# A change to a kernel

A Trainium2 kernel in raw Bass. Each change is traced through the code before it is run; then its result is given, and at the end why.

## The inputs

From the reference program:

~~~python
D_MODEL = 1024
BATCH = 1
SEQ = 256
DEPTH = 2
N_A_LAYERS = DEPTH // 2
N_B_LAYERS = DEPTH - N_A_LAYERS
A_HEADS = 8
A_DK = 128
A_DV = 128
A_KEY_W = A_HEADS * A_DK
A_VAL_W = A_HEADS * A_DV
A_CONV_CH = 2 * A_KEY_W + A_VAL_W
A_IN_W = A_CONV_CH + A_VAL_W + 2 * A_HEADS
CONV_W = 4
CHUNK = 64
B_HEADS = 8
B_DH = 128
B_W = B_HEADS * B_DH
MOBA_BLOCK = 256
MOBA_TOPK = 3
Q_SUB = 32
N_BUCKETS = 32
MAX_DIST = 2048
EPS = 1e-6
N_MIXERS = 2
RET_HEADS = 4
RET_QK_DIM = D_MODEL // RET_HEADS
RET_V_DIM = 2 * D_MODEL // RET_HEADS
RET_QK_WIDTH = RET_HEADS * RET_QK_DIM
RET_WIDTH = RET_HEADS * RET_V_DIM
ROPE_BASE = 10000.0
ATT_HEADS = 16
ATT_HEAD_DIM = 2 * D_MODEL // ATT_HEADS
ATT_WIDTH = ATT_HEADS * ATT_HEAD_DIM
LEFT_CHUNKS = 8
BAND = (LEFT_CHUNKS + 1) * CHUNK
MAX_REL = 2 * CHUNK
N_RET_LAYERS = (DEPTH + 1) // 2
N_ATT_LAYERS = DEPTH // 2
_drawn_inputs = setup_inputs
def setup_inputs(seed=0):
    out = dict(first_inputs(seed))
    for name, value in second_inputs(seed + 1).items():
        if name != "x":
            out[name + "_2"] = value
    return out
def setup_inputs(seed=0):
    import zlib
    import numpy as np
    out = dict(_drawn_inputs(seed))
    spreads = {}
    factors = {'a_norm_g': 4.999,
     'a_out_norm_g': 8.0,
     'kv_norm_g': 8.0,
     'b_norm_g': 8.0,
     'rel_bias': 2.736,
     'final_norm_g': 4.723,
     'att_q_g_2': 7.877,
     'att_k_g_2': 7.725}
    for name, (base, spread) in spreads.items():
        noise = np.random.default_rng([zlib.crc32(name.encode()), seed]).standard_normal(out[name].shape)
        drawn = base * np.exp(spread * noise) if base else spread * noise
        out[name] = jnp.asarray(drawn.astype(out[name].dtype))
    for name, factor in factors.items():
        out[name] = (out[name] * factor).astype(out[name].dtype)
    return out
~~~

## The kernel

This version passes the check below. Parts that the changes do not touch are left out, as marked.

~~~python
import numpy as np
import concourse.bass as bass
from concourse import mybir
from contextlib import ExitStack
P = 128
S = 256
D = 1024
KT = D // P
HEADS = 8
DH = 128
EPS = 1e-6
F32 = mybir.dt.float32
# ... lines 13 to 28 left out
LEVELS = 7
N_CHUNKS = 112
RAW = 3
UNITS = 4
ADA_PAIRS = 24
JOB_OUT_A, JOB_B, JOB_OUT_B, JOB_C, JOB_OUT_C, JOB_D, JOB_OUT_D, N_JOBS = 16, 20, 36, 40, 64, 68, 100, 104
def chunks_of(job):
    if job < JOB_OUT_C:
        return [job]
    if job < JOB_D:
        return [JOB_OUT_C + 2 * (job - JOB_OUT_C) + h for h in range(2)]
    if job < JOB_OUT_D:
        return [job + 4]
    return [JOB_OUT_D + 4 + 2 * (job - JOB_OUT_D) + h for h in range(2)]
# ... lines 43 to 51 left out
def two_blocks(nc, x_in, wts, ada_w, cols_in, const_in, lmask_in, w_ab, rel_b, rel_d, dtab, pos, out,
               scr_b, scr_d):
    ctx = ExitStack()
    with ctx:
        def sb(name, shape, dt=F32):
            return ctx.enter_context(nc.sbuf_tensor(name, shape, dt))
        def sem(name):
            return ctx.enter_context(nc.semaphore(name))
        raw = sb("raw", [P, RAW, KT, 256])
        whi = sb("whi", [P, UNITS, 4, 256], F32R)
        wlo = sb("wlo", [P, UNITS, 4, 256], F32R)
        hhi = sb("hhi", [P, KT, S], F32R)
        hlo = sb("hlo", [P, KT, S], F32R)
# ... lines 65 to 67 left out
        ohi = sb("ohi", [P, 16, S], F32R)
        olo = sb("olo", [P, 16, S], F32R)
# ... lines 70 to 73 left out
        ones = sb("ones", [P, P])
# ... lines 75 to 78 left out
        mod = sb("mod", [P, 48])
# ... lines 80 to 86 left out
        def col(name, k=0):
            return cols[:, COLS[name] + k:COLS[name] + k + 1]
# ... lines 89 to 130 left out
        hf, xsq = A(6144, 8, S), A(8192, 8, S)
# ... lines 132 to 152 left out
        ps = [ctx.enter_context(nc.psum_tensor(f"ps{i}", [P, 512], F32)) for i in range(8)]
        pj = [ps[0], ps[1]]
        ssb = ps[2]
# ... lines 156 to 180 left out
        def v2(b, w=S):
            return b[:, :].rearrange("p (a b) -> p a b", b=w)
# ... lines 183 to 196 left out
        w_units_sem = sem("w_units")
        hi_ok_sem = sem("hi_ok")
        lo_ok_sem = sem("lo_ok")
        sq_ok_sem = sem("sq_ok")
        xsq_ok_sem = sem("xsq_ok")
        xsq_add_sem = sem("xsq_add")
# ... lines 203 to 205 left out
        m1_add_sem = sem("m1_add")
        ss_ok_sem = sem("ss_ok")
        ss_read_sem = sem("ss_read")
# ... lines 209 to 211 left out
        xg_hi_sem = sem("xg_hi")
        xg_lo_sem = sem("xg_lo")
        z0_scaled_sem = sem("z0_scaled")
        h_ok_sem = sem("h_ok")
# ... lines 216 to 272 left out
        bias_ok_sem = sem("bias_ok")
# ... lines 274 to 282 left out
        out_ok_sem = sem("out_ok")
# ... lines 284 to 287 left out
        boot_sem = sem("boot")
        tt_ok_sem = sem("tt_ok")
        ntm_zero_sem = sem("ntm_zero")
        ntm_ok_sem = sem("ntm_ok")
        tt_diag_sem = sem("tt_diag")
        u32_ok_sem = sem("u32_ok")
        mask_in_ok_sem = sem("mask_in_ok")
# ... lines 295 to 300 stand in the diff
        def _(sp):
            sp.dma_start(x[:, 0:4, :], x_in[:, 0:4, :]).then_inc(x_in_sem, 16)
            sp.dma_start(x[:, 4:8, :], x_in[:, 4:8, :]).then_inc(x_in_sem, 16)
            sp.dma_start(cols[:, :], cols_in).then_inc(cols_in_sem, 16)
            for c in range(N_CHUNKS):
                if c >= RAW:
                    sp.wait_ge(lo_ok_sem, max(2 * (c - RAW) + 2, 0))
                sp.dma_start(raw[:, c % RAW, :, :].rearrange("p a b -> p (a b)"), wts[laid_at(c)]).then_inc(raw_in[c % RAW], 16)
                if c == 0:
                    sp.dma_start(cst[:, :], const_in).then_inc(const_in_sem, 16)
                    sp.dma_start(A(6144, 8, 16), w_ab).then_inc(ab_in_sem, 16)
                    sp.dma_start(mask_in, lmask_in).then_inc(lmask_in_sem, 16)
                    sp.dma_start(A(8192, 8, parts=32), rel_b).then_inc(rel_in_sem, 16)
                for n in range(ADA_PAIRS):
                    if c == (ADA_AT[n - 1] + 3 if n else 8):
                        sp.wait_ge(ada_mul_sem, n)
                        sp.dma_start(ring[:, :, :, :].rearrange("p u a b -> p u (a b)"), ada_w[2 * n:2 * n + 2].rearrange("u p f -> p u f")).then_inc(ada_in_sem, 16)
                if c == 4:
# ... lines 319 to 329 stand in the diff
            pool.memset(epsc[:, 0:1], EPS).then_inc(ones_ok_sem, 1)
            pool.memset(epsc[:, 1:2], 1.0).then_inc(ones_ok_sem, 1)
            pool.memset(epsc[:, 2:3], 128 * EPS * EPS)
            pool.memset(epsc[:, 3:4], EPS * EPS).then_inc(ones_ok_sem, 1)
            pool.memset(fb[0:8, 256:512], NEG).then_inc(ones_ok_sem, 1)
            pool.memset(rt16[:, 3, :], 1.0).then_inc(ones_ok_sem, 1)
# ... lines 336 to 364 left out
            pool.tensor_scalar(ang, ang, col("inv_freq"), None, ALU.mult).then_inc(rope_in_sem, 1)
            pool.wait_ge(rope_in_sem, 2)
            pool.tensor_scalar(tr1, ang, float(1.0 / (2 * np.pi)), 12582912.0, ALU.mult, ALU.add).then_inc(rope_in_sem, 1)
            pool.wait_ge(rope_in_sem, 3)
            pool.tensor_scalar(tr1, tr1, 12582912.0, None, ALU.subtract).then_inc(rope_in_sem, 1)
# ... lines 370 to 373 left out
            for n, cc in enumerate((c1, c2, c3)):
                pool.wait_ge(rope_in_sem, 4 + 2 * n)
                pool.tensor_scalar(tr2, tr1, cc, None, ALU.mult).then_inc(rope_in_sem, 1)
                pool.wait_ge(rope_in_sem, 5 + 2 * n)
                pool.tensor_tensor(ang, ang, tr2, ALU.subtract).then_inc(rope_in_sem, 1)
# ... lines 379 to 381 left out
            pool.tensor_scalar(ang, ang, float(np.pi / 2), None, ALU.add).then_inc(rope_in_sem, 1)
            pool.wait_ge(rope_in_sem, 11)
            pool.tensor_scalar(tr2, ang, float(np.pi), -two_pi, ALU.is_gt, ALU.mult).then_inc(rope_in_sem, 1)
            pool.wait_ge(rope_in_sem, 12)
            pool.tensor_tensor(tr2, tr2, ang, ALU.add).then_inc(rope_in_sem, 1)
# ... lines 387 to 391 left out
            for a in range(0, P, 32):
                pool.dma_start(bias_b[a:a + 32, :, 0:256], bass.AP(scr_b.tensor, 127 - a, [[8 * 512 - 1, 32], [512, 8], [1, 256]])).then_inc(bias_ok_sem, 16)
                pool.dma_start(bias_b[a:a + 32, :, 256:384], bass.AP(scr_b.tensor, 255 - a, [[8 * 512 - 1, 32], [512, 8], [1, 128]])).then_inc(bias_ok_sem, 16)
# ... lines 395 to 397 left out
            pool.tensor_scalar(fd[:, 0:127], fd[:, 127:254], 0.0, fd[:, 127:128], ALU.mult, ALU.add).then_inc(fd_ok_sem, 1)
            pool.tensor_scalar(fd[:, 384:512], fd[:, 255:383], 0.0, fd[:, 383:384], ALU.mult, ALU.add).then_inc(fd_ok_sem, 1)
            pool.wait_ge(fd_ok_sem, 2)
            pool.dma_start(scr_d[0:32].rearrange("p h t -> h p t"), fd[:, :].unsqueeze(1).to_broadcast([16, 32, 512])).then_inc(scr_out_sem, 16)
            pool.wait_ge(scr_out_sem, 32)
# ... lines 403 to 411 stand in the diff
        def _(pe):
            own_ss = [0]
            def mm(o, l, r, start, stop, skip=True):
                return pe.matmul(o, l, r, start=start, stop=stop, skip_group_check=skip)
            def bank_empty(J):
                if J < 14:
                    pe.wait_ge(conv_ok_sem, max(J - 1, 0))
                else:
                    pe.wait_ge(bank_free[J % 2], max(J // 2 - 6, 0))
            def job(J, form, hi, lo, ready=None, split=None, at={}, heads=2, ready_sem=h_ok_sem):
                bank = v2(pj[J % 2])
                bank_empty(J)
                cs = chunks_of(J)
                for n, c in enumerate(cs):
                    for half in range(2):
                        unit = 2 * c + half
                        pe.wait_ge(lo_ok_sem, unit + 1)
                        for kk in range(4):
                            k = 4 * half + kk
                            kx = 8 * n + k
                            if kx in at:
                                at[kx]()
                            if split is not None and kx % heads == 0:
                                pe.wait_ge(o_split_sem, split + kx // heads + 1)
                            if ready is not None and n == 0:
                                pe.wait_ge(ready_sem, ready + k + 1)
                            for t in range(2):
                                w = slice(t * P, t * P + P)
                                for a, (ws, hs) in enumerate(((whi, hi), (whi, lo), (wlo, hi))):
                                    first = n == 0 and k == 0 and t == 0 and a == 0
                                    last = n == len(cs) - 1 and k == KT - 1 and a == 2
                                    if form == "T":
                                        m = mm(bank[:, t, :], ws[:, unit % UNITS, kk, w], hs[:, kx, :], first, last)
                                    else:
                                        m = mm(bank[:, t, :], hs[:, kx, w], ws[:, unit % UNITS, kk, :], first, last)
                        m.then_inc(w_units_sem, 1)
# ... lines 448 to 458 stand in the diff
                    m = mm(bank[:, u:u + 1], ada_sum[:, u, :], ones[:, 0:1], True, True)
                m.then_inc(ada_used_sem, 1)
            def ada_group(i):
                first = ADA_GROUPS[i][0]
                pe.wait_ge(ada_mul_sem, first + 4)
                pe.wait_ge(mod_ok_sem, first - 1)
                for u in range(8):
                    m = mm(ps[7][:, u:u + 1], ada_kept[:, u, :], ones[:, 0:1], True, True)
                m.then_inc(ada_used_sem, 4)
            def ada_after(J):
                for n in range(ADA_EARLY, ADA_PAIRS):
                    if n in ADA_GROUPS[0] or n in ADA_GROUPS[1]:
                        continue
                    if ADA_AT[n] == (J + 3 if J >= JOB_D else J):
                        if J >= JOB_D:
                            pe.wait_ge(pT_v_sem, 2 * (4 + (J - JOB_D) // 4))
                        pe.wait_ge(mod_ok_sem, n - 1)
                        ada(n)
# ... lines 477 to 481 left out
            sums(lambda t: xsq_a[:, 4 * (t // 2) + t % 2, :], 4, S, sq_ok_sem, lambda t: t // 2 + 1)
# ... lines 483 to 491 left out
            for i in range(4):
                job(2 * i, "T", hhi, hlo, ready=0 if i == 0 else None)
                if i == 0:
# ... lines 495 to 499 left out
                    mm(ps[4][0:8, 0:S], A(8192, 8, parts=32), onehot, True, True).then_inc(bias_ps_sem, 1)
# ... lines 501 to 508 left out
            def parts(J, s0, s1):
                for s in range(s0, s1):
                    unit = 2 * J + s // 4
                    if s == 0:
                        bank_empty(J)
                    if s % 4 == 0:
                        pe.wait_ge(lo_ok_sem, unit + 1)
# ... lines 516 to 519 left out
                    if s % 4 == 3:
                        m.then_inc(w_units_sem, 1)
# ... lines 522 to 529 left out
            def masked(p):
                pe.wait_ge(eg_ok_sem, p + 1)
                mm(ps[2 + 3 * (p % 2)][:, :], ident_r[:, :], causal_r[:, :].unsqueeze(1).to_broadcast([P, 4, P]), False, True).then_inc(mask_acc_sem, 1)
# ... lines 533 to 544 left out
            pe.wait_ge(ss_read_sem, 1)
# ... lines 546 to 593 left out
            for lv in range(1, LEVELS):
                J = 9 + lv
                last = lv == LEVELS - 1
# ... lines 597 to 675 left out
            def output_sums(p):
                pe.wait_ge(osq_ok_sem, p + 1)
                mm(taken(slot_of_sum(p))[:, :], ones[:, :], osq[:, 2 * (p % 2):2 * (p % 2) + 2, :], True, True).then_inc(os_ok_sem, 1)
# ... lines 679 to 684 left out
            def out_tiles(J, k0, k1, split):
                for k in range(k0, k1):
                    unit = 2 * J + k // 4
                    if k == 0:
                        bank_empty(J)
                    if k % 4 == 0:
                        pe.wait_ge(lo_ok_sem, unit + 1)
                    if k % 2 == 0:
                        pe.wait_ge(o_split_sem, split + k // 2 + 1)
                    for t in range(2):
                        for a, (ws, hs) in enumerate(((whi, ohi), (whi, olo), (wlo, ohi))):
                            m = mm(v2(pj[J % 2])[:, t, :], ws[:, unit % UNITS, k % 4, t * P:t * P + P], hs[:, k, :],
                                   k == 0 and t == 0 and a == 0, k == KT - 1 and a == 2)
                return m
            for k in range(0, KT, 2):
                m = out_tiles(JOB_OUT_A, k, k + 2, 0)
                if k == 0:
                    output_sums(2)
                if k == 2:
                    m.then_inc(w_units_sem, 1)
                if k == 6:
                    m.then_inc(w_units_sem, 2)
                m = out_tiles(JOB_OUT_A + 1, k, k + 2, 0)
                if k == 0:
# ... lines 709 to 719 stand in the diff
                mm(ssb[:, :], ones_r[:, :], sqh[:, 2 * k:2 * k + 2, :], True, False)
                mm(ssb[:, :], ones_r[:, :], sql[:, 2 * k:2 * k + 2, :], False, True).then_inc(ss_ok_sem, 1)
                own_ss[0] += 1
            def scores(i, soft0, q_ready):
                q_ready()
                pe.wait_ge(t_soft_sem, 2 * (soft0 + i))
                for hh in range(2):
                    mm(ps[3 + hh][:, 0:256], qn[:, hh, P:S], kn[:, hh, :], True, False)
                    m = mm(ps[3 + hh][:, 256:384], qn[:, hh, 0:P], kn[:, hh, 0:P], False, True)
                    m.then_inc(s_ok_sem, 1)
            def attend(J0, pairs, soft0, o0, h_q, h_kv, normed, ready, extra):
                def turn(i):
                    pe.wait_ge(p_soft_sem, soft0 + i + 1)
                    if soft0 == 0:
                        pe.wait_ge(ss_read_sem, own_ss[0])
# ... lines 735 to 742 left out
                def mix(i):
                    pe.wait_ge(pT_v_sem, 2 * (soft0 + i) + 2)
                    Jv = J0 + 4 * i + 3
                    pe.wait_ge(bank_free[Jv % 2], Jv // 2 - 5)
                    pe.wait_ge(o_split_sem, o0 + i)
                    for hh in range(2):
                        mm(ps[6][:, hh * S:hh * S + S], vs[:, 0, hh * P:hh * P + P], pt[:, hh, 0:256], hh == 0, False)
                        m = mm(ps[6][:, hh * S + P:hh * S + S], vs[:, 1, hh * P:hh * P + P], pt[:, hh, 256:384], False, hh == 1)
                    m.then_inc(o_ok_sem, 1)
                def banks_copied(J):
                    for b in range(2):
                        pe.wait_ge(bank_free[b], J // 2 + (2 if b == 0 else 1) - 6)
                for i in range(pairs):
                    J = J0 + 4 * i
                    h_1, h_2 = (h_kv, h_q) if normed else (h_q, h_kv)
# ... lines 758 to 764 stand in the diff
                    job(J + 1, "T", *h_1)
                    extra(J + 1)
                    if i:
                        turn(i - 1)
                    if normed:
                        head_sums(i, 0)
                    job(J + 2, "T", *h_2, ready=ready if i == 0 and not normed else None)
# ... lines 772 to 774 left out
                    if normed:
                        head_sums(i, 1)
                    job(J + 3, "S", *h_kv)
                    extra(J + 3)
                    if normed:
# ... lines 780 to 783 left out
            turn_last, mix_last = attend(JOB_B, 4, 0, 4, (hhi, hlo), (ohi[:, 8:16, :], olo[:, 8:16, :]), False, 8, ada_after)
            out_tiles(JOB_OUT_B, 0, 4, 4).then_inc(w_units_sem, 1)
            out_tiles(JOB_OUT_B, 4, 6, 4)
            turn_last()
            out_tiles(JOB_OUT_B + 1, 0, 2, 4)
            mix_last()
# ... lines 790 to 799 stand in the diff
                    pe.wait_ge(bank_free[Jv % 2], Jv // 2 - 5)
                pe.wait_ge(sd_ok_sem, h + 1)
                pe.wait_ge(o_split_sem, 8 + 2 * h)
                for t in range(4):
                    b = ps[3 + t // 2]
                    c0 = (t % 2) * S
                    mm(b[:, c0:c0 + S], vs[:, 0, t * P:t * P + P], sd[:, 0:256], t % 2 == 0, False)
                    m = mm(b[:, c0 + P:c0 + S], vs[:, 1, t * P:t * P + P], sd[:, 256:384], False, t % 2 == 1)
                m.then_inc(o_ok_sem, 1)
            def sums_c(h):
                if h < 3:
                    sums(lambda t: sq4[:, t, :], 2, S, o_add_sem, lambda t: h + 1)
                else:
                    sums(lambda t: sq4[:, t, :], 4, S, o_sq_sem, lambda t: h + 1)
            for h in range(4):
                J = JOB_C + 6 * h
                job(J, "T", hhi, hlo, ready=24 if h == 0 else None)
                ada_after(J)
                if h:
                    mix_c(h - 1)
                job(J + 1, "T", hhi, hlo)
                ada_after(J + 1)
                job(J + 2, "T", hhi, hlo)
# ... lines 823 to 836 stand in the diff
                ada_after(J + 4)
                job(J + 5, "S", hhi, hlo)
                ada_after(J + 5)
            mix_c(3)
# ... lines 841 to 858 stand in the diff
            def ln_exp_set():
                act.add_instruction(mybir.InstLoadActFuncSet(name=nc.get_next_instruction_name(), act_func_set_id=6, ins=[], outs=[]))
            def high(c, halves=range(2)):
                if c >= N_CHUNKS:
                    return
                for half in halves:
                    unit = 2 * c + half
                    act.wait_ge(raw_in[c % RAW], 16 * (c // RAW + 1))
                    act.wait_ge(w_units_sem, max(unit + 1 - UNITS, 0))
                    act.wait_ge(lo_ok_sem, max(unit + 1 - UNITS, 0))
                    act.activation(whi[:, unit % UNITS, :, :], raw[:, c % RAW, 4 * half:4 * half + 4, :], ACT.Copy).then_inc(hi_ok_sem, 1)
            def at_job(J):
                for c in chunks_of(J):
                    high(c + 1)
                act.wait_ge(w_units_sem, 2 * chunks_of(J)[-1] + 2)
            def bank(J):
                return v2(pj[J % 2])
            def bank_taken(e, J):
                e.wait_ge(bank_free[J % 2], J // 2 - 5)
            def rsqrt(dst, width, scale):
                ss_n[0] += 1
                act.wait_ge(ss_ok_sem, ss_n[0])
                act.activation(dst, ssb[:, 0:width] if len(dst.shape) == 2 else v2(ssb), ACT.Ln, scale=scale, bias=epsc[:, 0:1]).then_inc(ss_read_sem, 1)
                act.wait_ge(ss_read_sem, ss_n[0])
                act.activation(dst, dst, ACT.Exp, scale=-0.5).then_inc(rs_ok_sem, 1)
            def split_h(prep, src, dst, shift=None, tiles=range(KT)):
                for t in tiles:
                    act.wait_ge(hf_ok_sem, {0: 0, 3: 12, 4: 20}[prep] + t + 1)
                    if shift is None:
                        act.activation(dst[:, t, :], src[:, t, :], ACT.Copy).then_inc(hh_ok_sem, 1)
                    else:
                        act.activation(dst[:, t, :], src[:, t, :], ACT.Identity, bias=shift(t)).then_inc(hh_ok_sem, 1)
            def square_x(J0, gain=None):
                for n in range(4):
                    J = J0 + n
                    if J0 == JOB_OUT_C:
                        for c in chunks_of(J)[0 if n else 1:]:
                            high(c + 1)
# ... lines 897 to 903 stand in the diff
                            act.activation(hhi[:, t, :], x[:, t, :], ACT.Copy, scale=col("b_norm", t)).then_inc(xg_hi_sem, 1)
                    if gain is None:
                        act.activation(xsq[:, 2 * n:2 * n + 2, :], x[:, 2 * n:2 * n + 2, :], ACT.Square).then_inc(sq_ok_sem, 1)
                    else:
                        for t in (2 * n, 2 * n + 1):
                            m = act.activation(xsq[:, t, :], x[:, t, :], ACT.Square, scale=gain(t))
                        m.then_inc(sq_ok_sem, 1)
            ln_exp_set()
            act.wait_ge(x_in_sem, 32)
            for t in range(4):
                act.activation(xsq_a[:, 2 * t:2 * t + 2, :], x[:, 2 * t:2 * t + 2, :], ACT.Square).then_inc(xsq_ok_sem, 1)
# ... lines 915 to 918 left out
            act.activation(gq, cols[:, COLS["final_norm"]:COLS["final_norm"] + KT], ACT.Square).then_inc(gq_ok_sem, 1)
            act.wait_ge(cols_in_sem, 16)
            act.activation(sil[:, :], cols[:, COLS["cond"]:COLS["cond"] + KT], ACT.Silu).then_inc(sil_ok_sem, 1)
# ... lines 922 to 925 left out
            def first_tap(J):
                k, i = (1 - J % 2, J // 2) if J < 8 else (2, J - 8)
                act.wait_ge(w_units_sem, 2 * J + 2)
# ... lines 929 to 936 left out
            def key_square(i):
                act.wait_ge(silu_ok_sem, 2 * i + 1)
                act.wait_ge(ss_col_sem, max(i - 1, 0))
                act.activation(ksq[i % 2], kh[:, 2 * i:2 * i + 2, :], ACT.Square).then_inc(ksq_ok_sem, 1)
            for J in range(8):
# ... lines 942 to 947 left out
                if J == 1:
# ... lines 949 to 951 left out
                    act.activation(rt16[:, 1, :], rt16[:, 1, :], ACT.Exp, scale=-1.0).then_inc(rowsv_sem, 1)
# ... lines 953 to 957 left out
                    act.activation(gq, gq, ACT.Exp, scale=0.5).then_inc(gq_ok_sem, 1)
                    act.wait_ge(const_in_sem, 16)
                    act.activation(ident_r[:, :], ident, ACT.Copy).then_inc(const_r_sem, 1)
                    act.activation(causal_r[:, :], causal, ACT.Copy).then_inc(const_r_sem, 1)
                    act.activation(ones_r[:, :], ones[:, :], ACT.Copy).then_inc(const_r_sem, 1)
# ... lines 963 to 967 left out
            act.activation(hc[:, 4, :], hc[:, 2, :], ACT.Exp, scale=0.5).then_inc(ce_sem, 1)
            act.wait_ge(bcol_ok_sem, 1)
            act.activation(hc[:, 5, :], hc[:, 0, :], ACT.Exp).then_inc(ce_sem, 1)
            def state_decay(p):
                act.wait_ge(gb_ok_sem, p + 1)
                act.wait_ge(nt_ok_sem, max(p - 1, 0))
                act.activation(eg[p % 2], v2(ps[2 + 3 * (p % 2)])[:, :, P:S], ACT.Exp).then_inc(eg_ok_sem, 1)
# ... lines 975 to 1011 left out
            def gate_z(J):
                i = J - 12
                act.wait_ge(w_units_sem, 2 * J + 2)
                act.activation(zt[:, 2 * i:2 * i + 2, :], bank(J), ACT.Silu).then_inc(bank_free[J % 2], 1)
            for lv in range(1, LEVELS):
                J = 9 + lv
                high(J + 1, range(1))
                if lv == LEVELS - 1:
                    for g in range(4):
                        act.wait_ge(x_ok_sem, LEVELS - 2 + g + 1)
                        act.activation(xs[64:P, g, :], ps[2 + g][64:P, 0:256], ACT.Copy).then_inc(xc_ok_sem, 1)
                    for g in range(4):
                        b, free, n = slot(slot_of_level(lv, g))
                        act.wait_ge(tr_ok_sem, g + 1)
                        act.activation(uu[:, 4 * g:4 * g + 4, :], v2(b, P), ACT.Copy).then_inc(free, 1)
# ... lines 1027 to 1051 left out
                if lv >= 2:
                    for p in ((lv - 2,) if lv < 6 else ()):
                        act.activation(qsq[:, 2 * p:2 * p + 2, :], qh[:, 2 * p:2 * p + 2, :], ACT.Square, scale=0.128).then_inc(qsq_ok_sem, 1)
# ... lines 1055 to 1109 left out
                            act.activation(hhi[:, t, :], hf[:, t, :], ACT.Copy, scale=col("b_norm", t)).then_inc(hh_ok_sem, 1)
# ... lines 1111 to 1221 left out
        def _(dve):
# ... lines 1223 to 1227 left out
            def low(c, halves=range(2)):
                if c >= N_CHUNKS:
                    return
                low_only(c, halves)
                if c in ADA_AT[ADA_EARLY:]:
                    n = ADA_AT.index(c)
                    if ADA_EARLY < n < 20 and n - 1 not in ADA_GROUPS[0] and n - 1 not in ADA_GROUPS[1]:
                        take_mod(n - 1)
                    pair_sums(n)
            def low_only(c, halves=range(2)):
                for half in halves:
                    unit = 2 * c + half
# ... lines 1240 to 1245 left out
            def sums_done(J):
                dve.wait_ge(w_units_sem, 2 * chunks_of(J)[-1] + 2)
            def bank(J):
                return v2(pj[J % 2])
# ... lines 1250 to 1314 left out
            def take_group(i):
# ... lines 1316 to 1318 left out
                dve.tensor_tensor(mod[:, 2 * n:2 * n + 8], ps[7][:, 0:8], cols[:, a0:a0 + 8], ALU.add).then_inc(mod_ok_sem, 4)
            def take_mod(n, bank=ps[7], taken=mod_ok_sem):
                dve.wait_ge(ada_used_sem, n + 1)
                a0 = COLS["ada_b"] + 2 * n
                dve.tensor_tensor(mod[:, 2 * n:2 * n + 2], bank[:, 0:2], cols[:, a0:a0 + 2], ALU.add).then_inc(taken, 1)
# ... lines 1324 to 1327 left out
            for J in range(8):
                low(J + 1)
                conv(J)
                if J == 0:
# ... lines 1332 to 1334 left out
                    dve.scalar_tensor_tensor(out=rt16[:, 1, :], in0=rt16[:, 0, :], scalar=-1.0, in1=rt16[:, 0, :], op0=ALU.mult, op1=ALU.max).then_inc(rows_ok_sem, 1)
                    dve.wait_ge(bias_ps_sem, 1)
                    dve.tensor_copy(fb[0:8, 0:S], ps[4][0:8, 0:S]).then_inc(bias_sb_sem, 1)
                if J == 2:
# ... lines 1339 to 1344 left out
                    for c in range(2):
                        cs = slice(c * P, c * P + P)
# ... lines 1347 to 1358 left out
            dve.tensor_tensor(hc[:, 3, :], hc[:, 3, :], hc[:, 2, :], ALU.subtract).then_inc(bias_col_sem, 1)
            def pair_matrices(p):
# ... lines 1361 to 1368 left out
                dve.tensor_tensor(qkd[:, b4, :], v2(bq, P), ee[p % 2], ALU.mult).then_inc(nt_ok_sem, 1)
# ... lines 1370 to 1387 left out
            def take_rows(lv):
                dve.wait_ge(tp_ok_sem, lv)
                n = 1 << lv
                for i in range(4):
                    T = tt32[block_of(i), :, :].rearrange("p m c -> p (m c)").rearrange("p (a two b) -> p a two b", two=2, b=n)[:, :, 0, :]
# ... lines 1393 to 1430 left out
            for p in range(4):
                dve.wait_ge(st_ok_sem, p + 1)
                dve.tensor_copy(st[:, 2 * p:2 * p + 2, :], v2(ps[2 + p], P)[:, 2:4, :]).then_inc(stv_sem, 1)
# ... lines 1434 to 1442 left out
            def add_q(i):
# ... lines 1444 to 1446 left out
                dve.tensor_tensor(osq[:, p2, :], osq[:, p2, :], qsq[:, 2 * i:2 * i + 2, :], ALU.add).then_inc(osq_ok_sem, 1)
            add_q(0)
            add_q(1)
            for i in range(4):
# ... lines 1451 to 1456 left out
                own(dve.scalar_tensor_tensor(out=oof[:, :, :], in0=v2(ps[2 + i]), scalar=col("a_out"), in1=ors[:, p2, :], op0=ALU.mult, op1=ALU.mult))
                dve.wait_ge(dve_own_sem, steps[0])
                if i == 3:
                    dve.wait_ge(bank_free[1], 2)
                own(dve.tensor_tensor(oof[:, :, :], oof[:, :, :], zt[:, 2 * i:2 * i + 2, :], ALU.mult))
                if i == 0:
                    dve.wait_ge(scr_out_sem, 16)
                split_o(oof[:, :, :], 2 * i, 2).then_inc(o_split_sem, 1)
            def add_x(J0, gate=None, before_last=None):
                for n in range(4):
                    J = J0 + n
                    if n == 3 and before_last is not None:
# ... lines 1469 to 1475 stand in the diff
                        for c in chunks_of(J)[0 if n else 1:]:
                            low(c + 1)
                    elif n == 0:
# ... lines 1479 to 1505 stand in the diff
                        own_ts = dve.scalar_tensor_tensor(out=ts[:, hh, :], in0=ps[3 + hh][:, 0:384], scalar=DH ** -0.5, in1=bias[:, 2 * i + hh, :], op0=ALU.mult, op1=ALU.add)
                        own_ts.then_inc(t_soft_sem, 1)
                        dve.wait_ge(t_soft_sem, 2 * si + hh + 1)
                        for a, (c0, c1) in enumerate(((0, 256), (256, 384))):
                            m = dve.tensor_reduce(sm[:, 0, 2 * hh + a:2 * hh + a + 1], ts[:, hh, c0:c1], AX.X, ALU.max, negate=True)
                        m.then_inc(m_ok_sem, 1)
                def low_squares(i, k):
                    b = slice(2 * k, 2 * k + 2)
                    dve.wait_ge(qk_sq_sem, 4 + 2 * i + k + 1)
                    dve.tensor_tensor(sql[:, b, :], sqb[:, b, :], sqh[:, b, :].bitcast(F32), ALU.subtract).then_inc(sq_lo_sem, 1)
# ... lines 1516 to 1524 left out
                def finish(i):
                    dve.wait_ge(o_ok_sem, soft_o + i + 1)
                    dve.wait_ge(o_split_sem, (16 if normed else 4) + i)
                    Jz = J0 + 4 * i + (2 if normed else 1)
                    dve.wait_ge(bank_free[Jz % 2], Jz // 2 - 5)
# ... lines 1530 to 1532 left out
                for i in range(pairs):
# ... lines 1534 to 1548 left out
                    if normed:
                        next_rs()
                        dve.wait_ge(s_ok_sem, 2 * (soft0 + i))
                        dve.scalar_tensor_tensor(out=qn[:, :, :], in0=qraw[:, :, :], scalar=col("att_q"), in1=rsb[:, 0:2, :], op0=ALU.mult, op1=ALU.mult).then_inc(qk_ok_sem, 1)
                    lows(J + 3)
                    if normed:
                        next_rs()
                        dve.scalar_tensor_tensor(out=kn[:, :, :], in0=kraw[:, :, :], scalar=col("att_k"), in1=rsb[:, 2:4, :], op0=ALU.mult, op1=ALU.mult).then_inc(qk_ok_sem, 1)
# ... lines 1557 to 1565 left out
            def lo_of(prep, t, gain, hi, lo):
                dve.wait_ge(hh_ok_sem, 8 * prep + t + 1)
                dve.scalar_tensor_tensor(out=lo[:, t, :], in0=hf[:, t, :], scalar=col(gain, t), in1=hi[:, t, :].bitcast(F32), op0=ALU.mult, op1=ALU.subtract).then_inc(h_ok_sem, 1)
            kv_lo = lambda t: lo_of(1, t, "kv_norm", ohi[:, 8:16, :], olo[:, 8:16, :])
            for n in range(4):
                dve.tensor_tensor(hf[:, 2 * n:2 * n + 2, :], x[:, 2 * n:2 * n + 2, :], wide(rsb[:, 0, :], 2), ALU.mult).then_inc(hf_ok_sem, 1)
# ... lines 1572 to 1575 left out
            dve.tensor_tensor(qn[:, :, :], bank(JOB_B), wide(rsb[:, 0, :], 2), ALU.mult).then_inc(bank_free[JOB_B % 2], 1)
# ... lines 1577 to 1581 left out
            dve.tensor_tensor(zs[:, 0:2, :], bank(JOB_B + 1), wide(rsb[:, 0, :], 2), ALU.mult).then_inc(z0_scaled_sem, 1)
# ... lines 1583 to 1586 left out
            dve.wait_ge(bias_ok_sem, 128)
# ... lines 1588 to 1607 left out
            def finish_c(h, b):
                if b == 0:
                    next_rs()
                dve.wait_ge(o_split_sem, 8 + 2 * h + b)
                own(dve.tensor_tensor(of[:, :, :], v2(ps[3 + b]), wide(rsb[:, 0, :], 2), ALU.mult))
                dve.wait_ge(dve_own_sem, steps[0])
                for t in range(2):
                    k = 2 * b + t
                    own(dve.scalar_tensor_tensor(out=of[:, t, :], in0=of[:, t, :], scalar=col("ret_gn", 4 * h + k), in1=zs_c[:, 4 * (h % 2) + k, :], op0=ALU.mult, op1=ALU.mult))
                split_o(of[:, :, :], 4 * h + 2 * b, 2).then_inc(o_split_sem, 1)
            def add_squares(h):
                dve.wait_ge(o_sq_sem, h + 1)
                dve.tensor_tensor(sq4[:, 0:2, :], sq4[:, 0:2, :], sq4[:, 2:4, :], ALU.add).then_inc(o_add_sem, 1)
            for h in range(4):
                J = JOB_C + 6 * h
                for k, to in enumerate((qn, kn)):
# ... lines 1624 to 1632 left out
                    dve.tensor_tensor(rt2[:, :, :], bank(J + k), wide(sint, 2), ALU.mult).then_inc(bank_free[(J + k) % 2], 1)
                    dve.wait_ge(dve_own_sem, steps[0])
                    dve.wait_ge(bank_free[(J + k) % 2], (J + k) // 2 - 5)
                    dve.tensor_tensor(to[:, 0, :], rt1[:, 0, :], rt2[:, 1, :], ALU.subtract)
                    dve.tensor_tensor(to[:, 1, :], rt2[:, 0, :], rt1[:, 1, :], ALU.add).then_inc(rope_ok_sem, 1)
                if h == 0:
                    for n in range(2):
                        dve.wait_ge(m1_sq_sem, 4)
                        dve.wait_ge(m1_add_sem, n)
                        if n == 0:
                            dve.tensor_tensor(xsq[:, 4:8, :], xsq[:, 0:4, :], xsq[:, 4:8, :], ALU.add).then_inc(m1_add_sem, 1)
                        else:
                            dve.tensor_tensor(xsq[:, 6:8, :], xsq[:, 4:6, :], xsq[:, 6:8, :], ALU.add).then_inc(m1_add_sem, 1)
# ... lines 1646 to 1651 left out
                    final_x(4 * h - 4)
                    final_x(4 * h - 3)
                lows(J + 3)
                dve.wait_ge(sc_ok_sem, h + 1)
                dve.wait_ge(o_ok_sem, 8 + h)
                dve.tensor_tensor(sd, ps[5][:, 0:384], dmat[:, h, :], ALU.mult).then_inc(sd_ok_sem, 1)
# ... lines 1658 to 1665 stand in the diff
            finish_c(3, 1)
            dve.wait_ge(mod_ok_sem, 11)
            add_x(JOB_OUT_C, gate=16)
            take_group(1)
            dve.wait_ge(mod_ok_sem, 19)
            scaled_gain(1)
            dve.wait_ge(dve_own_sem, steps[0])
# ... lines 1673 to 1680 stand in the diff
def shape_tables():
    import math
    cst = np.zeros((P, N_CONST), np.float32)
    cst[:, C_IDENT:C_IDENT + P] = np.eye(P)
    j, i = np.arange(P)[:, None], np.arange(P)[None, :]
    cst[:, C_CAUSAL:C_CAUSAL + P] = np.where(i >= j, 0, NEG)
# ... lines 1687 to 1784 left out
~~~

## The check

Each version is built for the chip and then run in the instruction-level simulator with its race detector on. The run must end, and the outputs must be finite and agree with the reference within bounds. A version can fail by a data race, a semaphore race, a deadlock, NaN or inf, wrong values, a read of memory that it has not written, or a refusal by the build. The simulator fills memory that was never written with NaN and refuses most reads of bytes that still belong to an earlier tile.

## Change 1, to the kernel above

~~~diff
--- before.py
+++ after.py
@@ -295,6 +295,8 @@
         rowsv_sem = sem("rowsv")
         raw_in = [sem(f"raw_in{i}") for i in range(RAW)]
         ada_in_sem = sem("ada_in")
+        tile_done_sem = sem("tile_done")
+        x6_ok_sem = sem("x6_ok")
         bank_free = [sem(f"bank_free{i}") for i in range(2)]
         block = ctx.enter_context(nc.Block())
         @block.sync
@@ -319,11 +321,15 @@
                     sp.dma_start(posi[:, :], pos.partition_broadcast(P)).then_inc(pos_in_sem, 16)
                 if c == JOB_B + 2:
                     sp.dma_start(dmat[:, :, :], dtab).then_inc(dtab_in_sem, 16)
-            for n in range(4):
+            for n in range(3):
                 J = JOB_OUT_D + n
                 sp.wait_ge(bank_free[J % 2], J // 2 - 5)
                 sp.dma_start(out[:, 2 * n:2 * n + 2, :], x[:, 2 * n:2 * n + 2, :]).then_inc(out_ok_sem, 16)
-            sp.wait_ge(out_ok_sem, 64)
+            sp.wait_ge(x6_ok_sem, 4)
+            sp.dma_start(out[:, 6, :], x[:, 6, :]).then_inc(out_ok_sem, 16)
+            sp.wait_ge(bank_free[(N_JOBS - 1) % 2], (N_JOBS - 1) // 2 - 5)
+            sp.dma_start(out[:, 7, :], x[:, 7, :]).then_inc(out_ok_sem, 16)
+            sp.wait_ge(out_ok_sem, 80)
         @block.gpsimd
         def _(pool):
             pool.memset(ones[:, :], 1.0).then_inc(ones_ok_sem, 1)
@@ -403,9 +409,12 @@
             pool.wait_ge(o_split_sem, 16)
             bias_d = A(bias_at, 16, 384)
             for a in range(0, P, 32):
+                if a:
+                    pool.wait_ge(w_units_sem, 2 * (JOB_OUT_C + a // 16))
                 pool.dma_start(bias_d[a:a + 32, :, 0:256], bass.AP(scr_d.tensor, 127 - a, [[16 * 512 - 1, 32], [512, 16], [1, 256]])).then_inc(bias_ok_sem, 16)
                 pool.dma_start(bias_d[a:a + 32, :, 256:384], bass.AP(scr_d.tensor, 255 - a, [[16 * 512 - 1, 32], [512, 16], [1, 128]])).then_inc(bias_ok_sem, 16)
             pool.wait_ge(bias_ok_sem, 2 * 128)
+            pool.wait_ge(h_ok_sem, 40)
             pool.memset(bias_d[0:64, :, 192:256], NEG).then_inc(boot_sem, 1)
             pool.memset(bias_d[0:64, :, 320:384], NEG).then_inc(boot_sem, 1)
         @block.tensor
@@ -448,11 +457,40 @@
             def sums(src, n, width, cnt_sem, cnt):
                 pe.wait_ge(ss_read_sem, own_ss[0])
                 for t in range(n):
-                    if cnt_sem is not None:
-                        pe.wait_ge(cnt_sem, cnt(t))
+                    pe.wait_ge(cnt_sem, cnt(t))
                     m = mm(ssb[:, 0:width], ones[:, :], src(t), t == 0, t == n - 1)
                 m.then_inc(ss_ok_sem, 1)
                 own_ss[0] += 1
+            def x_sums_begin(n):
+                pe.wait_ge(ss_read_sem, own_ss[0])
+                pe.wait_ge(xsq_add_sem, 2 * n)
+                pe.wait_ge(sq_ok_sem, 5 * n + 1)
+                for t in (0, 1, 6):
+                    mm(ssb[:, 0:S], ones[:, :], xsq[:, t, :], t == 0, False)
+            def x_sums_end(n):
+                pe.wait_ge(sq_ok_sem, 5 * n + 2)
+                mm(ssb[:, 0:S], ones[:, :], xsq[:, 7, :], False, True).then_inc(ss_ok_sem, 1)
+                own_ss[0] += 1
+            def job_by_tiles(J, between=None):
+                banks = (pj[J % 2], ps[6])
+                bank_empty(J)
+                cs = chunks_of(J)
+                for n, c in enumerate(cs):
+                    last = n == len(cs) - 1
+                    for t, k in [(t, k) for t in range(2) for k in range(KT)] if last else [(None, k) for k in range(KT)]:
+                        unit = 2 * c + k // 4
+                        if k % 4 == 0:
+                            pe.wait_ge(lo_ok_sem, unit + 1)
+                        for tile in range(2) if t is None else (t,):
+                            for a, (ws, hs) in enumerate(((whi, ohi), (whi, olo), (wlo, ohi))):
+                                m = mm(banks[tile][:, 0:S], ws[:, unit % UNITS, k % 4, tile * P:tile * P + P], hs[:, 8 * n + k, :],
+                                       n == 0 and k == 0 and a == 0, last and k == KT - 1 and a == 2)
+                        if t == 0 and k == KT - 1:
+                            m.then_inc(tile_done_sem, 1)
+                        elif t != 0 and k % 4 == 3:
+                            m.then_inc(w_units_sem, 1)
+                        if t == 1 and k == 5 and between is not None:
+                            between()
             def ada(n, bank=ps[7]):
                 pe.wait_ge(ada_mul_sem, n + 1)
                 for u in range(2):
@@ -709,11 +747,8 @@
                     output_sums(3)
             m.then_inc(w_units_sem, 1)
             ada(ADA_EARLY - 1)
-            for J in range(JOB_OUT_A + 2, JOB_B):
-                job(J, "T", ohi, olo)
-            def x_sums(n):
-                pe.wait_ge(xsq_add_sem, 2 * n)
-                sums(lambda t: xsq[:, (0, 1, 6, 7)[t], :], 4, S, sq_ok_sem, lambda t: 4 * n - 2 + (3, 3, 4, 4)[t])
+            job(JOB_OUT_A + 2, "T", ohi, olo)
+            job_by_tiles(JOB_OUT_A + 3, lambda: x_sums_begin(1))
             def head_sums(i, k):
                 pe.wait_ge(ss_read_sem, own_ss[0])
                 pe.wait_ge(sq_lo_sem, 2 * i + k + 1)
@@ -758,7 +793,7 @@
                     if normed:
                         job(J, "T", *h_q, ready=ready if i == 0 else None)
                     elif i == 0:
-                        job(J, "T", *h_q, ready=0, ready_sem=xg_lo_sem, at={4: lambda: x_sums(1)})
+                        job(J, "T", *h_q, ready=0, ready_sem=xg_lo_sem, at={4: lambda: x_sums_end(1)})
                     else:
                         job(J, "T", *h_q, ready=16 if i == 1 else None)
                     extra(J)
@@ -790,10 +825,10 @@
             out_tiles(JOB_OUT_B + 1, 2, 6, 4)
             out_tiles(JOB_OUT_B, 6, 8, 4).then_inc(w_units_sem, 2)
             out_tiles(JOB_OUT_B + 1, 6, 8, 4).then_inc(w_units_sem, 1)
-            for J in range(JOB_OUT_B + 2, JOB_C):
-                job(J, "T", ohi, olo)
+            job(JOB_OUT_B + 2, "T", ohi, olo)
+            job_by_tiles(JOB_OUT_B + 3, lambda: x_sums_begin(2))
             ada_group(0)
-            x_sums(2)
+            x_sums_end(2)
             keep_warm(10)
             def mix_c(h):
                 for Jv in (JOB_C + 6 * h + 4, JOB_C + 6 * h + 5):
@@ -823,14 +858,14 @@
                 ada_after(J + 2)
                 if h:
                     sums_c(h - 1)
-                else:
-                    sums(lambda t: xsq[:, 6 + t, :], 2, S, m1_add_sem, lambda t: 2)
                 pe.wait_ge(rope_ok_sem, 2 * h + 2)
                 pe.wait_ge(sd_ok_sem, h)
                 for kt in range(2):
                     mm(ps[5][:, 0:256], kn[:, kt, 0:P], qn[:, kt, :], kt == 0, False)
                     m = mm(ps[5][:, 256:384], kn[:, kt, P:S], qn[:, kt, P:S], False, kt == 1)
                 m.then_inc(sc_ok_sem, 1)
+                if h == 0:
+                    sums(lambda t: xsq[:, 6 + t, :], 2, S, m1_add_sem, lambda t: 2)
                 job(J + 3, "T", hhi, hlo)
                 ada_after(J + 3)
                 job(J + 4, "S", hhi, hlo)
@@ -841,18 +876,21 @@
             for J in range(JOB_OUT_C, JOB_D):
                 if J == JOB_OUT_C:
                     job(J, "T", ohi, olo, split=8, at={4: lambda: sums_c(3)})
+                elif J < JOB_D - 1:
+                    job(J, "T", ohi, olo)
                 else:
-                    job(J, "T", ohi, olo)
-                ada_after(J)
+                    job_by_tiles(J, lambda: x_sums_begin(3))
             ada_group(1)
-            x_sums(3)
+            x_sums_end(3)
             keep_warm(8)
             turn_last, mix_last = attend(JOB_D, 8, 4, 16, (hhi, hlo), (hhi, hlo), True, 32, ada_after)
             for J in range(JOB_OUT_D, N_JOBS):
                 if J == JOB_OUT_D:
                     job(J, "T", ohi, olo, split=16, at={8: turn_last, 12: mix_last})
+                elif J < N_JOBS - 1:
+                    job(J, "T", ohi, olo)
                 else:
-                    job(J, "T", ohi, olo)
+                    job_by_tiles(J)
         @block.scalar
         def _(act):
             ss_n = [0]
@@ -897,7 +935,16 @@
                     elif n != 1:
                         high(max(J, J0 + 1) + 1)
                     if n == 3:
-                        high(chunks_of(J0 + 4)[0] + 1, range(1))
+                        for t in (6, 7):
+                            if t == 6:
+                                act.wait_ge(x6_ok_sem, (JOB_OUT_A, JOB_OUT_B, JOB_OUT_C).index(J0) + 1)
+                            else:
+                                high(chunks_of(J0 + 4)[0] + 1, range(1))
+                                bank_taken(act, J)
+                            if J0 == JOB_OUT_A:
+                                act.activation(hhi[:, t, :], x[:, t, :], ACT.Copy, scale=col("b_norm", t)).then_inc(xg_hi_sem, 1)
+                            act.activation(xsq[:, t, :], x[:, t, :], ACT.Square, scale=1.0 if gain is None else gain(t)).then_inc(sq_ok_sem, 1)
+                        continue
                     bank_taken(act, J)
                     if J0 == JOB_OUT_A:
                         for t in (2 * n, 2 * n + 1):
@@ -1469,7 +1516,7 @@
                         before_last()
                     if n >= 2 and J0 < JOB_OUT_D:
                         i = (JOB_OUT_A, JOB_OUT_B, JOB_OUT_C).index(J0)
-                        dve.wait_ge(sq_ok_sem, 4 * i + 2 + n)
+                        dve.wait_ge(sq_ok_sem, 5 * i + 2 + n)
                         dve.wait_ge(xsq_add_sem, 2 * i + n - 2)
                         dve.tensor_tensor(xsq[:, 0:2, :], xsq[:, 0:2, :], xsq[:, 2 * n - 2:2 * n, :], ALU.add).then_inc(xsq_add_sem, 1)
                     if J0 >= JOB_OUT_C:
@@ -1479,27 +1526,50 @@
                         low(J0 + 2, range(1))
                     elif n > 1:
                         low(J + 1)
-                    if n == 3 and J0 < JOB_OUT_D:
-                        low(chunks_of(J0 + 4)[0] + 1, range(1))
+                    def add_tile(t):
+                        k = 2 * n + t
+                        summed = ps[6][:, 0:S] if n == 3 and t else bank(J)[:, t, :]
+                        if gate is None:
+                            return dve.tensor_tensor(x[:, k, :], summed, x[:, k, :], ALU.add)
+                        return dve.scalar_tensor_tensor(out=x[:, k, :], in0=summed, scalar=mod[:, gate + k:gate + k + 1], in1=x[:, k, :], op0=ALU.mult, op1=ALU.add)
+                    def low_of_next(t):
+                        dve.wait_ge(xg_hi_sem, t + 1)
+                        dve.scalar_tensor_tensor(out=hlo[:, t, :], in0=x[:, t, :], scalar=col("b_norm", t), in1=hhi[:, t, :].bitcast(F32), op0=ALU.mult, op1=ALU.subtract).then_inc(xg_lo_sem, 1)
+                    if n == 3:
+                        i = (JOB_OUT_A, JOB_OUT_B, JOB_OUT_C, JOB_OUT_D).index(J0)
+                        dve.wait_ge(tile_done_sem, i + 1)
+                        add_tile(0).then_inc(x6_ok_sem, 1)
+                        if J0 == JOB_OUT_A:
+                            low_of_next(4)
+                            low_of_next(5)
+                            dve.wait_ge(x6_ok_sem, i + 1)
+                            low_of_next(6)
+                        sums_done(J)
+                        add_tile(1).then_inc(bank_free[J % 2], 1)
+                        if J0 == JOB_OUT_A:
+                            dve.wait_ge(bank_free[J % 2], J // 2 - 5)
+                            low_of_next(7)
+                        if J0 < JOB_OUT_D:
+                            low(chunks_of(J0 + 4)[0] + 1, range(1))
+                        continue
                     sums_done(J)
                     if gate is None:
                         dve.tensor_tensor(x[:, 2 * n:2 * n + 2, :], bank(J), x[:, 2 * n:2 * n + 2, :], ALU.add).then_inc(bank_free[J % 2], 1)
                         if n == 0:
                             low(J0 + 2, range(1, 2))
-                        if J0 == JOB_OUT_A:
-                            for m in (n - 1, n) if n == 3 else (n - 1,):
-                                for t in range(2 * m, 2 * m + 2) if m >= 0 else ():
-                                    dve.wait_ge(xg_hi_sem, t + 1)
-                                    dve.wait_ge(bank_free[(JOB_OUT_A + m) % 2], (JOB_OUT_A + m) // 2 - 5)
-                                    dve.scalar_tensor_tensor(out=hlo[:, t, :], in0=x[:, t, :], scalar=col("b_norm", t), in1=hhi[:, t, :].bitcast(F32), op0=ALU.mult, op1=ALU.subtract).then_inc(xg_lo_sem, 1)
+                        if J0 == JOB_OUT_A and n:
+                            dve.wait_ge(bank_free[(J - 1) % 2], (J - 1) // 2 - 5)
+                            low_of_next(2 * n - 2)
+                            low_of_next(2 * n - 1)
                     else:
-                        for t in range(2):
-                            k = 2 * n + t
-                            m = dve.scalar_tensor_tensor(out=x[:, k, :], in0=bank(J)[:, t, :], scalar=mod[:, gate + k:gate + k + 1], in1=x[:, k, :], op0=ALU.mult, op1=ALU.add)
-                        m.then_inc(bank_free[J % 2], 1)
+                        add_tile(0)
+                        add_tile(1).then_inc(bank_free[J % 2], 1)
             def attend(J0, pairs, soft0, bias, normed):
                 def scores_in(i):
                     si = soft0 + i
+                    if normed and i == 0:
+                        dve.wait_ge(bias_ok_sem, 256)
+                        dve.wait_ge(boot_sem, 2)
                     for hh in range(2):
                         dve.wait_ge(s_ok_sem, 2 * si + hh + 1)
                         dve.wait_ge(pT_ok_sem, max(2 * si + hh - 1, 0))
@@ -1658,8 +1728,10 @@
                 lows(J + 4)
                 if h:
                     finish_c(h - 1, 0)
+                if h == 3:
+                    finish_c(h - 1, 1)
                 lows(J + 5)
-                if h:
+                if 0 < h < 3:
                     finish_c(h - 1, 1)
             low(JOB_OUT_C + 1)
             finish_c(3, 0)
@@ -1673,8 +1745,6 @@
             next_rs()
             prepare(4, lambda t: gsc[:, 8 + t:9 + t], lambda t: mod[:, 24 + t:25 + t], hf, rsb[:, 0, :], hhi, hlo)
             low(chunks_of(JOB_D)[0] + 1, range(1, 2))
-            dve.wait_ge(bias_ok_sem, 256)
-            dve.wait_ge(boot_sem, 2)
             attend(JOB_D, 8, 4, A(bias_at, 16, 384), True)
             dve.wait_ge(mod_ok_sem, 23)
             add_x(JOB_OUT_D, gate=40)
~~~

### Trace

1. Hunks in order.
 - Two new semaphores: `tile_done_sem`, `x6_ok_sem`.
 - SP: stores of x tiles 6 and 7 are split; the final wait is 80.
 - Pool: throttling waits on `w_units_sem` between bias loads, and `h_ok_sem` 40 before the memsets.
 - PE: `sums` loses its None guard; `x_sums_begin`/`x_sums_end` (ssb = ps[2]) and `job_by_tiles` (pj and ps[6]) are new, and `job_by_tiles` is used for jobs 19, 39, 67 and 103.
 - PE: the h==0 `sums` moves behind the scores; `ada_after(J)` disappears from the OUT_C loop.
 - Act: tiles 6 and 7 are squared separately, with five `sq_ok_sem` increments per call.
 - DVE: new thresholds `5 * i + 2 + n`, `add_tile`, `low_of_next`, and a reordered n==3.
 - DVE: the bias waits move into `scores_in`; `finish_c(2, 1)` moves ahead of `lows(J + 5)`.

2. Do the `sq_ok_sem` counts agree? The old formula `4 * n - 2 + (3, 3, 4, 4)[t]` gave 5 and 6 for n=1, so two increments precede the first `square_x`. Now call A gives 3, 4, 5 for n=0..2, 6 for tile 6 and 7 for tile 7. `x_sums_begin(1)` waits 6 and `x_sums_end(1)` waits 7. Call B gives 8, 9, 10, 11, 12; the waits are 11 and 12. Call C ends at 16 and 17; the waits match. DVE waits 5i+2+n: i=0 gives 4 and 5, i=1 gives 9 and 10, so the pair being added is squared each time. `xsq_add_sem` 2n is two per call.

3. Are the accumulation flags right? In job 19 there is one chunk: tile 0 runs k=0..7 into ps[1] with start at k==0, a==0, then tile 1 into ps[6] with its own start. In job 67 (chunks 70, 71), chunk 70 alternates tiles, each bank started once; chunk 71 runs tile 0, then tile 1, without start. The Trainium skill's PSUM page says `first_mm` clears a whole bank's bits; each bank has one group, so nothing is cleared midway. In ssb, start falls on tile 0 only, and between begin and end only pj, ps[6] and ps[7] are written by printed lines. Tiles 0, 1, 6 and 7 are all covered.

4. Can DVE collide with PE? `tile_done_sem` is on the last matmul of tile 0, and tile 1 then writes only ps[6] in the last chunk, while DVE reads ps[1]. The skill's page on TensorE states that matmuls complete in order, so that increment covers tile 0.

5. Who used ps[6] before and after?
 - Job 39: `mix(3)` wrote it, and `out_tiles(..., 6, 8, 4)` waits `o_split_sem` 8, which follows the read in `finish`. Job 103 has the same shape through split=16.
 - Job 19: any slot use by `output_sums` is behind `o_split_sem` 4, waited at k=6 of job 16.
 - Job 67: the printed C lines use ps[2] to ps[5] and ps[7].
 - Afterwards: job 21 waits `bank_free[1]` ≥ 4, which `add_tile(1)` of job 19 raises, before `mix(0)`. `x_sums_end(2)` and `x_sums_end(3)` wait for tile 7's square, itself behind `bank_taken`, so even `keep_warm` follows the read. The body of `keep_warm` is left out, but that order covers ps[6].

6. Can `between` deadlock at t==1, k==5 of job 19? It needs tile 6's square, hence `x6_ok_sem` 1, hence `tile_done_sem` 1, already issued. DVE first does low(20), units 40 and 41, needing releases up to 38; job 18 supplies 38. Act first does high(20), with the same limits. Act's high(21, range(1)), unit 42, needs `w_units_sem` 39, given at t==1, k==3, and it stands after tile 6's square anyway. DVE's `sums_done(19)` needs 40, after `between`, and low_of_next(6) needs only Act. No cycle.
 Job 67: low(72) and high(72) need up to 142, which chunk 70 completes before the last chunk. high(73) half 0 needs 143, given at chunk 71's t==1, k==3. Job 39: unit 82 needs 79, likewise given.

7. Are unit releases right? `elif t != 0 and k % 4 == 3` fires for t None and t=1, twice per chunk. Unit 38 is read by both tiles and is released only after tile 1's k=3.

8. Do the `low_of_next` reads have ordered data? For t=4, 5 in n==3 there is no `bank_free` wait. The wait on `xg_hi_sem` 5 and 6 stands, and Act incremented it after `bank_taken` for job 18, raised by the DVE write of x[4:6]. The chain orders it. Tile 6 has `x6_ok_sem`, tile 7 has `bank_free`. The count reaches 8 in order 0..7, matching `ready=0` with `xg_lo_sem`. At n=1, `bank_free[0]` ≥ 3 is right for job 16.

9. SP: three stores of 16, plus two, gives 80. `x6_ok_sem` reaches 4 over four calls; the last wait is `bank_free[1]` ≥ 46, job 103's release. Slices [128, 256] match.

10. Pool waits 132, 136 and 140, all reached inside OUT_C. `h_ok_sem` 40 is the end of `prepare(4)` (job D has ready=32), and DVE reaches it without the bias. `scores_in(0)` then waits 256 and boot 2 before the first bias read. No cycle.

11. The h==0 `sums` sits after `sc_ok_sem`. DVE's adds precede its `lows(J + 3)` and do not wait on scores, so `m1_add_sem` 2 arrives. Could DVE's write of `sd` after `sc_ok_sem` 1 overlap xsq tiles 6 and 7, now read later? The address of `sd` is left out; this remains open. `finish_c(2, 1)` needs ps[4] from `mix_c(2)`, issued after job J of h=3; block 0 already passed the same point, and `lows(J + 5)` is not among its printed inputs.

12. Does removing `ada_after(J)` for J=64..67 drop a pair? It would if a non-group `ADA_AT[n]` lies in 64..67; then `mod_ok_sem` would never reach `ada_group(1)`'s wait. `ADA_AT` is left out. `scaled_gain(1)` and `wait_ge(mod_ok_sem, 19)` suggest that the last pairs before D form group 1, which `ada_after` skips, but that stays unproved. The lost None guard matters only for an unseen caller.

13. Legality: `add_tile` reads one PSUM operand and one SBUF operand, the mod column is a [P, 1] scalar, and Act's scale is an immediate or a column. All are allowed.

14. Weighing: every printed count, bank and wait closes. The riskiest new access is DVE's read of ps[6] against later PE writes; `bank_empty` of job 21 and the `sq_ok_sem` 5n+2 waits close it. Residual risk is the hidden `ADA_AT` (a hang) and the placement of `sd` (a race). The forecast is a pass.

Verdict before the run: it passes the check (chance of passing: 77 in 100).

### Result

The version passed the check.

## Why change 1 passed

A near version failed with a data race:

~~~text
PsumBankConflict: PSUM bank conflict (core 0): DVE READ(ps1) and the earlier PE WRITE(ps1) both use PSUM bank 1, partitions 0-31, and nothing orders them: the earlier instruction is PE instruction #1647 and engine DVE is only synchronized with PE instructions through #1629.
Prior Instruction I-2287 :  PE Matmult out=[dt.float32@ps1_set+256:[[512, 128], [1, 256]]] in=[dt.float32r@ohi_set+1280:[[4096, 128], [1, 256]], dt.float32r@wlo_set+3456:[[4096, 128], [1, 128]]] start_tensor_calc=False stop_tensor_calc=False tile_size=(128, 128) tile_position=(0, 0) 
[cut]
~~~

From that version to this one:

~~~diff
--- before.py
+++ after.py
@@ -473,5 +473,5 @@
                 own_ss[0] += 1
             def job_by_tiles(J, between=None):
-                bank = v2(pj[J % 2])
+                banks = (pj[J % 2], ps[6])
                 bank_empty(J)
                 cs = chunks_of(J)
@@ -484,6 +484,6 @@
                         for tile in range(2) if t is None else (t,):
                             for a, (ws, hs) in enumerate(((whi, ohi), (whi, olo), (wlo, ohi))):
-                                m = mm(bank[:, tile, :], ws[:, unit % UNITS, k % 4, tile * P:tile * P + P], hs[:, 8 * n + k, :],
-                                       n == 0 and k == 0 and tile == 0 and a == 0, last and k == KT - 1 and a == 2)
+                                m = mm(banks[tile][:, 0:S], ws[:, unit % UNITS, k % 4, tile * P:tile * P + P], hs[:, 8 * n + k, :],
+                                       n == 0 and k == 0 and a == 0, last and k == KT - 1 and a == 2)
                         if t == 0 and k == KT - 1:
                             m.then_inc(tile_done_sem, 1)
@@ -1529,7 +1529,8 @@
                     def add_tile(t):
                         k = 2 * n + t
+                        summed = ps[6][:, 0:S] if n == 3 and t else bank(J)[:, t, :]
                         if gate is None:
-                            return dve.tensor_tensor(x[:, k, :], bank(J)[:, t, :], x[:, k, :], ALU.add)
-                        return dve.scalar_tensor_tensor(out=x[:, k, :], in0=bank(J)[:, t, :], scalar=mod[:, gate + k:gate + k + 1], in1=x[:, k, :], op0=ALU.mult, op1=ALU.add)
+                            return dve.tensor_tensor(x[:, k, :], summed, x[:, k, :], ALU.add)
+                        return dve.scalar_tensor_tensor(out=x[:, k, :], in0=summed, scalar=mod[:, gate + k:gate + k + 1], in1=x[:, k, :], op0=ALU.mult, op1=ALU.add)
                     def low_of_next(t):
                         dve.wait_ge(xg_hi_sem, t + 1)
~~~

The riskiest place is DVE's early read of tile 0. `add_tile(0)` waits only for `tile_done_sem`, raised by tile 0's last matmul, while PE goes straight on to tile 1. In this version `banks = (pj[J % 2], ps[6])` sends tile 1 to ps[6], and `summed = ps[6][:, 0:S] if n == 3 and t else bank(J)[:, t, :]` fetches it there after `sums_done(J)`.

The near version kept both tiles in one bank through `bank[:, tile, :]`. Its message shows that: the PE write is at `ps1_set+256`, tile 1's half, with ohi offset 1280 (k = 5) and wlo offset 3456 (slot 3, kk 1). Tile 1's k = 0 to 5 with three products each is 18 matmuls, and 1629 + 18 = 1647. So #1629 is tile 0's last matmul and #1647 the third product at k = 5. The operands fit job 19 or job 39; likely job 19, the first.

The deciding rule is in the message and in the PSUM page: a TensorE write and a VectorE access to one bank and quadrant collide even at disjoint columns. The separate bank also gives each tile its own `first_mm`. Reuse of ps[6] is held off by `bank_empty` of job 21 before `mix(0)`.

On a chip. No chip run of this version is shown, and a pass in the simulator leaves that open.

The trace in hindsight. The forecast was right. Step 4 decided it: `tile_done_sem` covers tile 0, and tile 1 writes only ps[6]. Step 5 closed the bank's reuse. Recounted: the `sq_ok_sem` waits 6/7, 11/12 and 16/17; the unit limits 38, 39, 79, 142 and 143; the Pool waits 132, 136 and 140; the final store wait 46. Steps 11 and 12 rested on left-out lines, the address of `sd` and `ADA_AT`; the pass settles both in the simulator: no race on xsq tiles 6 and 7, and no lost pair that hangs `ada_group(1)`. Step 5 also left the body of `keep_warm` unseen.

To carry over. When a consumer is let in on half of a job's output while PE still computes the other half, check that the two halves lie in different PSUM banks, not just different columns, and that the added bank's last reader is awaited before its next writer.
